# A change to a kernel

A Trainium2 kernel in Tile. Each change is traced through the code before it is run; then its result is given, and at the end why.

## The inputs

From the reference program:

~~~python
D_MODEL = 1024
BATCH = 1
SEQ = 128
DEPTH = 2
DEC_BATCH = 1
DEC_SEQ = 512
PAST_LEN = 128
GRID_W = 64
HEAD_DIM = 64
N_EVEN = (DEPTH + 1) // 2
N_ODD = DEPTH // 2
H_A = 8
Q_RANK = 256
KV_RANK = 128
NOPE_A = 64
ROPE_A = 32
V_A = 64
QK_A = NOPE_A + ROPE_A
H_B = 8
NA_ROWS = 8
NA_COLS = 16
H_C = 8
KV_C = 2
H_D = 8
KV_D = 2
SWA_HALF = 128
QBLOCK = 128
ROPE_THETA = 10000.0
EPS = 1e-6
NEG_INF = -1e30
EVEN_SPLITS = (Q_RANK, KV_RANK, ROPE_A, H_A * V_A, H_B * HEAD_DIM, H_B * HEAD_DIM, H_B * HEAD_DIM, H_B * HEAD_DIM)
EVEN_IN = sum(EVEN_SPLITS)
EVEN_MIX = H_A * V_A + H_B * HEAD_DIM
ODD_SPLITS = (H_C * HEAD_DIM, KV_C * HEAD_DIM, KV_C * HEAD_DIM, H_C * HEAD_DIM, H_D * HEAD_DIM, KV_D * HEAD_DIM, KV_D * HEAD_DIM, H_D * HEAD_DIM)
ODD_IN = sum(ODD_SPLITS)
ODD_MIX = H_C * HEAD_DIM + H_D * HEAD_DIM
kernel_name = 'hybrid_diffusion_prefix_trunk_step'
~~~

The reference program's inputs, by name, type and shape:

~~~text
x_prompt: float32 [1, 128, 1024]
x_sample: float32 [1, 512, 1024]
cache_mla_ckv: float32 [1, 1, 128, 128]
cache_mla_krope: float32 [1, 1, 128, 32]
cache_na_k: float32 [1, 1, 8, 128, 64]
cache_na_v: float32 [1, 1, 8, 128, 64]
cache_gqa_k: float32 [1, 1, 2, 128, 64]
cache_gqa_v: float32 [1, 1, 2, 128, 64]
cache_swa_k: float32 [1, 1, 2, 128, 64]
cache_swa_v: float32 [1, 1, 2, 128, 64]
c: float32 [1, 1024]
c_ctx: float32 [1024]
norm_g: float32 [2, 1024]
w_mod: float32 [2, 1024, 3072]
b_mod: float32 [2, 3072]
w_in_even: float32 [1, 1024, 2976]
mla_qa_g: float32 [1, 256]
w_q_up: float32 [1, 256, 768]
mla_kva_g: float32 [1, 128]
w_kv_up: float32 [1, 128, 1024]
mla_q_g: float32 [1, 96]
mla_k_g: float32 [1, 96]
na_q_g: float32 [1, 64]
na_k_g: float32 [1, 64]
na_rpb: float32 [1, 8, 15, 31]
w_out_even: float32 [1, 1024, 1024]
w_in_odd: float32 [1, 1024, 2560]
gqa_q_g: float32 [1, 64]
gqa_k_g: float32 [1, 64]
swa_q_g: float32 [1, 64]
swa_k_g: float32 [1, 64]
swa_sink: float32 [1, 8]
w_out_odd: float32 [1, 1024, 1024]
~~~

## The kernel

This version passes the check below. Parts that the changes do not touch are left out, as marked.

~~~python
from contextlib import ExitStack
import numpy as np
import concourse.bass as bass
import concourse.tile as tile
from concourse import mybir
from concourse._compat import with_exitstack
F32 = mybir.dt.float32
F32R = mybir.dt.float32r
AF = mybir.ActivationFunctionType
OP = mybir.AluOpType
AX = mybir.AxisListType
PSUM = bass.MemoryType.PSUM
DRAM = bass.MemoryType.DRAM
D = 1024
EPS = 1e-6
# ... lines 16 to 23 left out
NW, NRAW = 9, 4
# ... lines 25 to 28 left out
def trunk_kernel(ctx: ExitStack, tc: tile.TileContext, a: dict):
    nc = tc.nc
    V, S, G, T = nc.vector, nc.scalar, nc.gpsimd, nc.tensor
    dma = nc.sync.dma_start
    def pool(name, side="left", bufs=1, space=None):
        kw = dict(name=name, bufs=bufs, reuse_waits="tile")
        if space is not None:
            kw["space"] = space
        else:
            kw["side"] = side
        return tc.alloc_tile_pool(**kw)
    psum = pool("psum", space=PSUM)
    def ps_s():
        return psum.tile([128, 2, 512], F32, tag="S", name="ps_s", bufs=2)
    def ps_t():
        return psum.tile([128, 512], F32, tag="T", name="ps_t", bufs=4)
    def f32(ap):
        return ap.bitcast(F32)
    const = pool("const")
    wp = pool("wp")
# ... lines 49 to 58 left out
    dma(out=cT, in_=a["cT"])
    dma(out=cols, in_=a["cols"])
    dma(out=ident, in_=a["ident"])
    V.memset(sc, 0.0)
    ce = const.tile([128, 8, 2], F32, name="ce")
    S.activation(out=ce, in_=cT, func=AF.Exp, scale=-1.0)
    V.tensor_scalar(out=ce, in0=ce, scalar1=1.0, scalar2=None, op0=OP.add)
    V.reciprocal(out=ce, in_=ce)
    V.tensor_tensor(out=sc[:, :, 0:2], in0=cT, in1=ce, op=OP.mult)
    for l in range(2):
        V.tensor_scalar(out=bs1[:, 8 * l:8 * l + 8], in0=cols[:, C_B + 24 * l + 8:C_B + 24 * l + 16],
                        scalar1=1.0, scalar2=None, op0=OP.add)
    V.tensor_scalar(out=gcol[:, 0:1], in0=cols[:, C_NAQ:C_NAQ + 1], scalar1=-(64 ** -0.5), scalar2=None, op0=OP.mult)
    V.tensor_scalar(out=gcol[:, 1:2], in0=cols[:, C_NAK:C_NAK + 1], scalar1=1.0, scalar2=None, op0=OP.mult)
    V.tensor_scalar(out=gcol[:, 2:3], in0=cols[:, C_MQ:C_MQ + 1], scalar1=-(96 ** -0.5), scalar2=None, op0=OP.mult)
    V.tensor_scalar(out=gcol[:, 3:4], in0=cols[:, C_MK:C_MK + 1], scalar1=1.0, scalar2=None, op0=OP.mult)
    epsc = const.tile([128, 1], F32, name="epsc")
    V.memset(epsc, EPS)
    def rstd(p, ss, n, d, nm, bias=None):
        w = p.tile([128, n], F32, tag="rw" + nm, name="rw", bufs=2)
        y = p.tile([128, n], F32, tag="ry" + nm, name="ry", bufs=2)
        t = p.tile([128, n], F32, tag="rt" + nm, name="rt", bufs=2)
        S.activation(out=y, in_=ss, func=AF.Ln, scale=1.0 / d, bias=epsc if bias is None else bias)
        if bias is None:
            V.tensor_scalar(out=w, in0=ss, scalar1=-0.5 / d, scalar2=-0.5 * EPS, op0=OP.mult, op1=OP.add)
        else:
            V.tensor_scalar(out=w, in0=ss, scalar1=1.0 / d, scalar2=bias, op0=OP.mult, op1=OP.add)
            V.tensor_scalar(out=w, in0=w, scalar1=-0.5, scalar2=None, op0=OP.mult)
        hold["act"] = S.activation(out=y, in_=y, func=AF.Exp, scale=-0.5).ins
        if n == 1:
            V.scalar_tensor_tensor(out=t, in0=y, scalar=y, in1=w, op0=OP.mult, op1=OP.mult)
        else:
            V.tensor_tensor(out=t, in0=y, in1=y, op=OP.mult)
            V.tensor_tensor(out=t, in0=t, in1=w, op=OP.mult)
        V.scalar_tensor_tensor(out=y, in0=t, scalar=1.5, in1=y, op0=OP.add, op1=OP.mult)
        return y
    def seg(src, off, n, nseg=1, stride=0):
        X = src.shape[1]
# ... lines 97 to 121 left out
    st = {"load": 0, "conv": 0}
    def load_raw():
# ... lines 124 to 129 left out
        if NRAW <= i < 8:
            t = yBt.rearrange("p a n -> p (a n)")[:, 512 * (i - NRAW):512 * (i - NRAW) + 512]
        else:
            t = wp.tile([128, 512], F32, tag="raw", name="raw", bufs=NRAW)
        hold["raw"] = dma(out=t[:, 0:ns * n].rearrange("p (s n) -> p s n", s=ns), in_=f(k)).ins
        raws[i] = t
    hold = {}
    def split_w(dst_hi, dst_lo, src, i):
        S.activation(out=dst_hi, in_=src, func=AF.Copy)
        (V if i % 2 else G).tensor_tensor(out=dst_lo, in0=src, in1=f32(dst_hi), op=OP.subtract)
    def after(key, f):
        with tc.issue_after(hold[key]):
            f()
    wextra = []
    def wtile():
# ... lines 145 to 150 left out
        return wp.tile([128, 2, 512], F32R, tag="W", name="W", bufs=NW)
    def conv(odd=None):
        i = st["conv"]
        if i >= len(pieces):
            return
        st["conv"] += 1
        c, k = pieces[i]
        _, ns, n = chunks[c]
        w = ns * n
        t = wtile()
        r = raws.pop(i)
        split_w(t[:, 0, 0:w], t[:, 1, 0:w], r[:, 0:w], i if odd is None else odd)
        W[c, k] = t
        if i < 4:
            after("raw", load_raw)
        elif i >= 8:
            load_raw()
    PASS = ((0, 0), (0, 1), (1, 0))
    def wmod_load(p, l, c0s, n, bufs):
        t = p.tile([128, 8, len(c0s) * n], F32, tag="wm", name="wm", bufs=bufs)
        src = a["w_mod"]
        for i, c0 in enumerate(c0s):
            hold["wm"] = dma(out=t[:, :, i * n:(i + 1) * n],
                in_=bass.AP(tensor=src.tensor, offset=src.offset + l * D * 3 * D + c0,
                            ap=[[3 * D, 128], [128 * 3 * D, 8], [1, n]])).ins
# ... lines 176 to 181 left out
        S.activation(out=out, in_=ps[:, 0:n], func=AF.Copy)
    def mod_cols(p, ms, ps):
# ... lines 184 to 186 left out
        V.tensor_reduce(out=mc, in_=ps[:, 0:256].rearrange("p (u g v) -> p u v g", u=2, g=4)[:, :, 0:2], axis=AX.X, op=OP.add)
        return mc
    def mod_T(l, j, p, ms, ps):
        mc = mod_cols(p, ms, ps)
        V.tensor_scalar(out=modS[:, l, j, :], in0=mc[:, 0], scalar1=bs1[:, 8 * l + j:8 * l + j + 1],
                        scalar2=cols[:, C_G + 8 * l + j:C_G + 8 * l + j + 1], op0=OP.add, op1=OP.mult)
        V.tensor_scalar(out=modB[:, l, j, :], in0=mc[:, 1], scalar1=cols[:, C_B + 24 * l + j:C_B + 24 * l + j + 1],
                        scalar2=None, op0=OP.add)
    def mod_G(l, i, p, ms, ps):
        mc = mod_cols(p, ms, ps)
        for u in range(2):
            j = 2 * i + u
            V.tensor_scalar(out=modG[:, l, j, :], in0=mc[:, u],
                            scalar1=cols[:, C_B + 24 * l + 16 + j:C_B + 24 * l + 17 + j], scalar2=None, op0=OP.add)
    def gate_rows(l, p, which, tag=None):
        gb = p.tile([128, 1024], F32, tag=tag or "gb%d" % which, name="gb%d" % which, bufs=1)
        for h in range(2):
            ps = ps_t()
            for i in range(4):
                T.transpose(ps[:, 128 * i:128 * i + 128], modG[:, l, 4 * h + i, which:which + 1].to_broadcast([128, 128]),
# ... lines 207 to 209 left out
    def xrow(x, t, perm):
        if t == 4:
            return a["x_prompt"]
        src = a["x_sample"]
        if perm:
            return bass.AP(tensor=src.tensor, offset=src.offset + 16 * t * D, ap=[[D, 16], [64 * D, 8], [1, D]])
        return src[128 * t:128 * t + 128, :]
    def norm_rows(p, x):
        j = yBt.rearrange("p a n -> p (a n)")[:, 1536:2560]
        ss = p.tile([128, 1], F32, tag="nss", name="nss", bufs=2)
        S.activation(out=j, in_=x, func=AF.Square, accum_out=ss)
        r = rstd(p, ss, 1, D, "n")
        V.tensor_scalar(out=x, in0=x, scalar1=r, scalar2=None, op0=OP.mult)
    def h_evac(hT, l, j, n0, n, ps, p, v, mix=False):
        sc_, sh_ = modS[:, l, j, v:v + 1], modB[:, l, j, v:v + 1]
        hi, lo = hT[:, j, 0, n0:n0 + n], hT[:, j, 1, n0:n0 + n]
        hold["h"] = S.activation(out=hi, in_=ps, func=AF.Identity, scale=sc_, bias=sh_).ins
# ... lines 227 to 229 left out
        else:
            V.tensor_scalar(out=t, in0=ps, scalar1=sc_, scalar2=sh_, op0=OP.mult, op1=OP.add)
        (V if mix and j % 2 or l == 0 and j == 7 else G).tensor_tensor(out=lo, in0=t, in1=f32(hi), op=OP.subtract)
    def tok_units(hT, t, c, c0, c1, post, last):
        box = {}
        def unit(k0):
            def f():
                if k0 == 0:
                    box["ps"] = ps_t()
                ps = box["ps"]
# ... lines 240 to 243 left out
                if last:
                    conv()
                    conv()
# ... lines 247 to 250 left out
    def gate_units(hT, c, c0, dst, p, last, bufs=2):
        box = {}
        def unit(hf, k0):
            def f():
                if hf == 0 and k0 == 0:
                    box["g"] = dst()
                if k0 == 0:
                    box["ps"] = ps_t()
                ps, g = box["ps"], box["g"]
# ... lines 260 to 264 left out
                if last and hf == 1:
                    conv()
                    conv()
# ... lines 268 to 276 left out
    filler = []
    credit = [0.0]
    rest = [0]
    def fill(ns):
        credit[0] += ns
        while len(filler) > rest[0] and credit[0] > 0:
            c, f = filler.pop(0)
# ... lines 284 to 289 left out
    def emit(units):
        for _, f in units:
# ... lines 292 to 299 left out
    def softmax_fin(P, den, n, w):
        V.reciprocal(out=den, in_=den)
        G.tensor_tensor(out=P, in0=P, in1=den[:, :, None].to_broadcast([128, n, w]), op=OP.mult)
# ... lines 303 to 309 left out
    def band_pair(p, Q, KH, KL, Vt, nb, sink, y, g, perm, budget, mid=None, late=False, pre=None):
# ... lines 311 to 314 left out
        def scores(j):
# ... lines 316 to 329 left out
            if sink is not None and j < 4:
                n = w + 1
                G.tensor_copy(out=P[:, :, w:n], in_=sink[2][:, :, None])
            den = p.tile([128, 2], F32, tag="den", name="den", bufs=4)
            if j < 4:
                n0 = BANDS[j][3]
                for e in range(2):
                    V.tensor_tensor_reduce(out=P[:, e, 0:w], in0=s[:, e, 0:w], in1=nb[e][:, n0:n0 + w], scale=1.0,
                                           scalar=3e38 if sink is None else sink[e][1], op0=OP.add, op1=OP.min,
                                           accum_out=m[:, e:e + 1])
                src = P
            else:
                V.tensor_reduce(out=m, in_=s[:, :, 0:w], axis=AX.X, op=OP.min)
# ... lines 343 to 346 left out
            for e in range(2):
                S.activation(out=P[:, e, 0:n], in_=src[:, e, 0:n], func=AF.Exp, scale=-1.0, bias=m[:, e:e + 1],
                             accum_out=den[:, e:e + 1])
            if sink is not None and j == 4:
# ... lines 351 to 353 left out
                V.tensor_tensor(out=den, in0=den, in1=es, op=OP.add)
            if j < 4 and late:
                V.reciprocal(out=den, in_=den)
                G.tensor_copy(out=rden[:, j].rearrange("p (e d) -> p e d", e=2), in_=den[:, :, None].to_broadcast([128, 2, 64]))
# ... lines 358 to 363 left out
            else:
                G.tensor_tensor(out=P[:, :, 0:w], in0=P[:, :, 0:w], in1=den[:, :, None].to_broadcast([128, 2, w]),
# ... lines 366 to 393 left out
        def out():
            o = ps_t()
            parts = (("c", 0, 2, 0), ("c", 11, 2, 256), (0, 1, 2, 0), (1, 2, 3, 0), (2, 6, 3, 128), (3, 10, 2, 256))
            for i, (kc, i0, nj, q0) in enumerate(parts):
                for e in range(2):
                    T.matmul(o[64 * e:64 * e + 64, q0:q0 + 128 * nj], lhsT=Vt(kc, e),
                             rhs=PT[e][:, i0:i0 + 3 * (nj - 1) + 1:3, :], start=(i == 0), stop=(i == len(parts) - 1),
# ... lines 401 to 427 left out
    class Full:
        def __init__(self, p, npair, prep, score, Vt, y, gates, g0, perm, budget, tail=None):
            self.__dict__.update(locals())
            self.P, self.PT, self.Pp = {}, {}, {}
        def gate(self, i):
            return self.gates[self.g0 + i]
        def s_step(self, h, t):
# ... lines 435 to 440 left out
            V.tensor_reduce(out=m, in_=s[:, :, 0:320], axis=AX.XY, op=OP.min)
            S.activation(out=P.rearrange("p (u n) -> p u n", u=2), in_=s[:, :, 0:320], func=AF.Exp, scale=-1.0, bias=m,
                         accum_out=den)
# ... lines 444 to 446 left out
        def p_step(self, i):
# ... lines 448 to 454 left out
            V.tensor_reduce(out=m, in_=s[:, :, 0:128], axis=AX.X, op=OP.min)
            for e in range(2):
                S.activation(out=P[:, e, :], in_=s[:, e, 0:128], func=AF.Exp, scale=-1.0, bias=m[:, e:e + 1],
                             accum_out=den[:, e:e + 1])
# ... lines 459 to 523 left out
    def hi_lo(p, hi, lo, src, gain=None):
# ... lines 525 to 535 left out
    def lo_of(out, src, hi, gain=None):
# ... lines 537 to 546 left out
    def k_dup(K, e, dst, src, gain=None):
# ... lines 548 to 555 left out
    y0 = pool("y0", side="right")
# ... lines 557 to 559 left out
    yAt = y0.tile([128, 4, 640], F32, name="yAt")
    yBt = yBp.tile([128, 4, 640], F32, name="yBt")
    upraw = yAt.rearrange("p a n -> p (a n)")
    yA = [yAt[:, i, :] for i in range(4)]
    yB = [yBt[:, i, :] for i in range(4)]
# ... lines 565 to 577 left out
    for t in range(5):
        x = sp.tile([128, 1024], F32, name="x%d" % t)
        dma(out=x, in_=xrow(None, t, False))
# ... lines 581 to 613 left out
        src = ps.rearrange("p (i n) -> p i n", i=4)
# ... lines 615 to 625 left out
    def start_mod(q, ms):
# ... lines 627 to 630 left out
        V.tensor_reduce(out=mc, in_=pc.rearrange("p (u g v) -> p u v g", u=4, g=4)[:, :, 0:2], axis=AX.X, op=OP.add)
        for i in range(2):
            j = 2 * q + i
            V.tensor_scalar(out=modS[:, 0, j, :], in0=mc[:, i], scalar1=bs1[:, j:j + 1],
                            scalar2=cols[:, C_G + j:C_G + j + 1], op0=OP.add, op1=OP.mult)
            V.tensor_scalar(out=modB[:, 0, j, :], in0=mc[:, 2 + i], scalar1=cols[:, C_B + j:C_B + j + 1],
                            scalar2=None, op0=OP.add)
# ... lines 638 to 652 left out
    def start_hs(q, ms):
        start_mod(q, ms)
        for j in (2 * q, 2 * q + 1):
            start_h(j)
            after("h", conv)
# ... lines 658 to 666 left out
    for _ in range(NW - 8):
        conv()
# ... lines 669 to 677 left out
    for e in range(2):
        G.memset(f32(KLB[e])[64 - 64 * e:128 - 64 * e, :], 0.0)
    def brow(t, r0, n):
        dma(out=t, in_=bass.AP(tensor=rows.tensor, offset=rows.offset + r0, ap=[[0, 128], [1, n]]))
    for e in range(2):
        for h0 in (0, 64):
            dma(out=naK[h0:h0 + 64, e], in_=a["nakT"][64 * e:64 * e + 64])
    dma(out=naV, in_=a["nav"])
    dma(out=maskB, in_=a["maskB"])
# ... lines 687 to 691 left out
    def b_cache(p):
        kn = bp.tile([128, 128], F32, tag="kn", name="kn", bufs=1)
        hold["kn"] = G.tensor_tensor(out=kn, in0=qk[p][:, 4, 128:256], in1=nakrow, op=OP.mult).ins
        dma(out=a["new_na_k"][2 * p:2 * p + 2].rearrange("h t d -> t h d"),
            in_=kn.rearrange("t (h d) -> t h d", h=2))
        hold["nav"] = dma(out=a["new_na_v"][2 * p:2 * p + 2].rearrange("h t d -> t h d"),
                          in_=vv[p][:, 4, :].rearrange("t (h d) -> t h d", h=2)).ins
    def b_post(p):
        def f(t, ps):
# ... lines 701 to 703 left out
            sq = bp.tile([128, 256], F32, tag="sq", name="sq", bufs=2)
            S.activation(out=sq, in_=q, func=AF.Square)
            ss = bp.tile([128, 4], F32, tag="ss", name="ss", bufs=2)
            V.tensor_reduce(out=ss, in_=sq.rearrange("p (h d) -> p h d", h=4), axis=AX.X, op=OP.add)
            r = rstd(bp, ss, 4, 64, "b")
            qv = q.rearrange("p (h d) -> p h d", h=4)
            G.tensor_tensor(out=qv, in0=qv, in1=r[:, :, None].to_broadcast([128, 4, 64]), op=OP.mult)
# ... lines 711 to 739 left out
    def b_bias(p):
        nb = []
        for e in range(2):
            r = bp.tile([128, 384], F32, tag="rpb", name="rpb", bufs=2)
            dma(out=r, in_=a["rpbT"][2 * p + e])
            t = bp.tile([128, 1152], F32, tag="nb", name="nb", bufs=2)
            G.memset(t[:, 256:384], 0.0)
            G.memset(t[:, 768:896], 0.0)
            G.tensor_tensor(out=t[:, 0:256], in0=maskB[:, 0:256], in1=r[:, 0:256], op=OP.subtract)
            G.tensor_tensor(out=t[:, 384:768], in0=maskB[:, 256:640], in1=r, op=OP.subtract)
            G.tensor_tensor(out=t[:, 896:1152], in0=maskB[:, 640:896], in1=r[:, 128:384], op=OP.subtract)
# ... lines 751 to 753 left out
    kr = e0p.tile([128, 6, 32], F32, name="kr")
    lats = {}
    def e0_post(t, ps):
        j = bp.tile([128, 256], F32, tag="sq", name="sq", bufs=2)
        ss = e0p.tile([128, 2], F32, tag="ess2", name="ess2", bufs=2)
        S.activation(out=j, in_=ps[:, 0:256], func=AF.Square, scale=1.0 / 16, accum_out=ss[:, 0:1])
        S.activation(out=j[:, 0:128], in_=ps[:, 256:384], func=AF.Square, scale=128 ** -0.5, accum_out=ss[:, 1:2])
        S.activation(out=kr[:, t, :], in_=ps[:, 384:416], func=AF.Copy)
        r = rstd(e0p, ss, 2, 1, "l")
        l = e0p.tile([128, 384], F32, tag="lat", name="lat", bufs=5)
        V.scalar_tensor_tensor(out=l[:, 0:256], in0=ps[:, 0:256], scalar=r[:, 0:1], in1=erow[:, 0:256],
                               op0=OP.mult, op1=OP.mult)
        V.scalar_tensor_tensor(out=l[:, 256:384], in0=ps[:, 256:384], scalar=r[:, 1:2], in1=erow[:, 256:384],
                               op0=OP.mult, op1=OP.mult)
        if t == 4:
            dma(out=a["new_mla_ckv"], in_=l[:, 256:384])
            dma(out=a["new_mla_krope"], in_=kr[:, 4, :])
# ... lines 771 to 775 left out
    for z, t0, n in groups:
        S.activation(out=sq0[:, t0:t0 + n], in_=z[:, :, 0:256], func=AF.Square)
        V.tensor_reduce(out=ss0[:, 4 * t0:4 * (t0 + n)], in_=sq0[:, t0:t0 + n].rearrange("p t (h d) -> p (t h) d", d=64),
                        axis=AX.X, op=OP.add)
    for z, t0, n in groups:
        S.activation(out=vv[0][:, t0:t0 + n], in_=z[:, :, 256:384], func=AF.Copy)
    r0 = rstd(bp, ss0, 20, 64, "b0")
    hold0 = hold["act"]
    for z, t0, n in groups:
        holdn = V.tensor_tensor(out=qk[0][:, t0:t0 + n].rearrange("p t (h d) -> p t h d", d=64),
                        in0=z[:, :, 0:256].rearrange("p t (h d) -> p t h d", d=64),
                        in1=r0[:, 4 * t0:4 * (t0 + n)].rearrange("p (t h) -> p t h", h=4)[:, :, :, None].to_broadcast([128, n, 4, 64]),
                        op=OP.mult).ins
    b_cache(0)
    with tc.issue_after(hold["nav"]):
        brow(erow, R_QA, 384)
        dma(out=kr[:, 5, :], in_=a["krope_c"])
        dma(out=upraw[:, 0:1024], in_=a["w_kv_up"])
        for k in range(2):
            dma(out=upraw[:, 1024 + 768 * k:1792 + 768 * k], in_=a["w_q_up"][128 * k:128 * k + 128, :])
    for p in range(4):
        if p == 0:
            u = gate_units(hT, "BP%d" % p, 384, new_gB, bp, True)
            with tc.issue_after(holdn):
                emit(u[:-4])
            with tc.issue_after(hold0), tc.issue_after(holdn):
                emit(u[-4:])
        if p == 0:
            with tc.issue_after(hold["kn"]):
# ... lines 805 to 810 left out
        if p < 3:
            b_new(p + 1)
            for t in range(5):
                filler.extend(tok_units(hT, t, "BP%d" % (p + 1), 0, 384, b_post(p + 1), False))
        else:
            for t in range(5):
                filler.extend(tok_units(hT, t, "E0", 0, 416, e0_post, t == 4))
# ... lines 818 to 822 left out
        drain()
    bp.release()
    ga = pool("ga")
    at = pool("at")
    Aq = at.tile([128, 5, 8, 96], F32, name="Aq")
    Ak = at.tile([128, 6, 8, 96], F32, name="Ak")
    Av = at.tile([128, 6, 8, 64], F32, name="Av")
    ep = pool("ep")
    wq = ep.tile([128, 2, 2, 768], F32R, name="wq")
# ... lines 832 to 843 stand in the diff
    split_w(wkv[:, 0, :], wkv[:, 1, :], upraw[:, 0:1024], 0)
# ... lines 845 to 884 stand in the diff
            for k in range(2):
                for x, y in PASS:
                    T.matmul(ps[:, u, 0:384], lhsT=LT[:, x, 128 * k:128 * k + 128],
                             rhs=wq[:, k, y, 384 * u:384 * u + 384], start=(n == 0), stop=(n == 5))
                    n += 1
        sq = ep.tile([128, 8, 96], F32, tag="esq", name="esq", bufs=1)
# ... lines 891 to 899 stand in the diff
        if t == 4:
            G.tensor_tensor(out=x, in0=x, in1=cg, op=OP.mult)
            return
        m1 = ep.tile([128, 8, 32], F32, tag="qm1", name="qm1", bufs=1)
        m2 = ep.tile([128, 8, 32], F32, tag="qm2", name="qm2", bufs=1)
        G.tensor_tensor(out=m1, in0=x, in1=cg, op=OP.mult)
        for i in range(2):
            G.tensor_tensor(out=m2[:, :, 16 * i:16 * i + 16], in0=Aq[:, t, :, 80 - 16 * i:96 - 16 * i],
                            in1=tabs[:, 1, t, None, 16 * i:16 * i + 16].to_broadcast([128, 8, 16]), op=OP.mult)
        V.tensor_tensor(out=x, in0=m1, in1=m2, op=OP.add)
    def e_up(t):
        l = lats.pop(t)
        ps = ps_t()
# ... lines 913 to 942 stand in the diff
            split_y(p, yts[l, t], src, t, t + l)
        for t in range(5):
            for hf in range(2):
                box = {}
                def unit(u, t=t, hf=hf, box=box):
                    def f():
                        rows_, cs = slice(128 * t, 128 * t + 128), slice(512 * hf, 512 * hf + 512)
# ... lines 950 to 957 stand in the diff
                            k = EARLY[l][i]
                            for j, (x, y) in enumerate(PASS):
                                T.matmul(ps, lhsT=yts[l, t][:, i, x, :], rhs=W["WO%d%d" % (l, hf), k][:, y, :],
                                         start=(i == 0 and j == 0), stop=(i == 3 and j == 2))
                            if t == 4:
                                conv()
# ... lines 964 to 973 stand in the diff
    yts = {}
    def mod_units(p, l, what):
        out = []
        for i in range(4 if what == "gate" else 8):
            box = {}
            def ld(i=i, box=box):
                if what == "gate":
                    box["wm"] = wmod_load(p, l, (2048 + 256 * i,), 256, 2)
                else:
                    box["wm"] = wmod_load(p, l, (1024 + 128 * i, 128 * i), 128, 2)
            def mv(i=i, box=box):
                box["ms"] = p.tile([128, 256], F32, tag="ms", name="ms", bufs=2)
                matvec(box["wm"], 256, box["ms"], ps_t())
            def tr(i=i, box=box):
                (mod_G if what == "gate" else mod_T)(l, i, p, box["ms"], ps_t())
            out.append((ld, mv, tr))
        return out
    mods = mod_units(ap, 0, "gate") + mod_units(ap, 1, "ss") + mod_units(ap, 1, "gate")
    mods[0][0]()
    mods[1][0]()
    for i, (ld, mv, tr) in enumerate(mods):
# ... lines 995 to 998 left out
        filler += [(1000, f), (250, tr)]
    AK = {}
    gmq, gmk = gcol[:, 2:3], gcol[:, 3:4]
    def a_prep(h):
# ... lines 1003 to 1005 left out
        transposes(p1, [Ak[:, t, h, :] for t in range(4)])
# ... lines 1007 to 1010 left out
        transposes(p3, [Ak[:, 5, h, :], Ak[:, 4, h, :], Aq[:, 4, h, :]])
# ... lines 1012 to 1016 left out
        if t == 4:
            for i, (x, y) in enumerate(PASS):
                T.matmul(s, lhsT=t_[x][:, 1280:1408], rhs=t_[y][:, 640:768], start=(i == 0), stop=(i == 2))
            return
        for i, (x, y) in enumerate(PASS):
            for u in range(2):
                T.matmul(s[:, u, 0:320], lhsT=t_[x][:, 768 + 128 * t:896 + 128 * t], rhs=t_[y][:, 320 * u:320 * u + 320],
                         start=(i == 0), stop=(i == 2))
    gA_rows = {}
    def gate_unit(v):
# ... lines 1027 to 1033 stand in the diff
    filler.clear()
    for i in range(4):
        filler.extend([(BUDA, lambda: None)] + lead[2 * i:2 * i + 2])
    while mix or pu:
        filler.extend(mix[:1] + pu[:1] + mix[1:2] + pu[1:2])
        del mix[:2], pu[:2]
    Full(ap, 4, a_prep, a_score, lambda kc, h: Av[:, kc, h, :], yA, gA, 0, True, BUDA).run()
    drain()
    def late_chunk(l, ps, yt, hf, i, i0=0, c0=0, c1=512):
        k = LATE[l][i]
# ... lines 1044 to 1047 left out
        S.activation(out=yt[:, :, 0, :], in_=src[:, i0:i1, 0:128], func=AF.Copy)
        V.tensor_tensor(out=yt[:, :, 1, :], in0=src[:, i0:i1, 0:128], in1=f32(yt[:, :, 0, :]), op=OP.subtract)
    def out_proj(l, src, p, gbs, start, half, done, first=None):
# ... lines 1051 to 1058 left out
        def load(t):
            q = ldp if l or t % 2 == 0 else p
            xres[t] = q.tile([128, 1024], F32, tag="xres", name="xres", bufs=5 if l else 1)
            dma(out=xres[t], in_=parts[l][128 * t:128 * t + 128, :])
# ... lines 1063 to 1072 left out
        for t in range(5):
# ... lines 1074 to 1080 left out
            for hf, c0, c1 in steps:
# ... lines 1082 to 1089 left out
                cs = slice(512 * hf + c0, 512 * hf + c1)
                tmp = p.tile([128, c1 - c0], F32, tag="otmp%d" % (c1 - c0), name="otmp", bufs=2 if l else 1)
                V.tensor_tensor(out=tmp, in0=ps, in1=gbs[int(t == 4)][:, cs], op=OP.mult)
                V.tensor_tensor(out=xres[t][:, cs], in0=xres[t][:, cs], in1=tmp, op=OP.add)
                half(t, cs, xres[t])
            done(t, xres[t])
    ap.release()
    at.release()
    ga.release()
    yBp.release()
    ldp = pool("ld", side="right")
# ... lines 1101 to 1108 stand in the diff
    ropeO = cp1.tile([128, 2, 5, 64], F32, name="ropeO")
    orow = cp1.tile([128, 520], F32, name="orow")
    nsink = cp1.tile([128, 8], F32, name="nsink")
    qscale = cp1.tile([128, 1], F32, name="qscale")
    kvC = cp1.tile([128, 5, 256], F32, name="kvC")
    V.memset(qscale, -(64 ** -0.5))
    gC, gD = [], []
    def new_g(lst):
        def f():
# ... lines 1118 to 1121 left out
    def tables(i, eng=G):
        t = cp1.tile([128, 2, 5, 64], F32, tag="tab%d" % (i % 2), name="tab", bufs=1)
        for u in range(2):
            r0 = 128 * i + 64 * u
            eng.tensor_tensor(out=t[:, u], in0=ropeO[:, u], in1=orow[:, None, r0:r0 + 64].to_broadcast([128, 5, 64]),
                            op=OP.mult)
        otabs[i] = t
    def rope_o(m1, m2, x, n, t, tab):
        def tb(u, c0, c1):
            return tab[:, u, t, None, c0:c1].to_broadcast([128, n, c1 - c0])
        V.tensor_tensor(out=m1, in0=x, in1=tb(0, 0, 64), op=OP.mult)
        if t < 4:
            for i in range(2):
                V.tensor_tensor(out=m2[:, :, 32 * i:32 * i + 32], in0=x[:, :, 32 - 32 * i:64 - 32 * i],
                                in1=tb(1, 32 * i, 32 * i + 32), op=OP.mult)
    def norm_rope(t, ps, parts):
        n = sum(x[0] for x in parts)
        sq = cp1.tile([128, 6, 64], F32, tag="sq", name="sq", bufs=1)
        m1 = cp1.tile([128, 6, 64], F32, tag="m1", name="m1", bufs=1)
        m2 = cp1.tile([128, 6, 64], F32, tag="m2", name="m2", bufs=1)
        S.activation(out=sq[:, 0:n], in_=heads(ps[:, 0:64 * n]), func=AF.Square)
        h = 0
        for k, tab, _ in parts:
            rope_o(m1[:, h:h + k], m2[:, h:h + k], heads(ps[:, 64 * h:64 * (h + k)]), k, t, tab)
            h += k
        ss = cp1.tile([128, 8], F32, tag="ss", name="ss", bufs=2)
        V.tensor_reduce(out=ss[:, 0:n], in_=sq[:, 0:n], axis=AX.X, op=OP.add)
        r = rstd(cp1, ss[:, 0:n], n, 64, "o%d" % n)
        if t < 4:
            G.tensor_tensor(out=m1[:, 0:n], in0=m1[:, 0:n], in1=m2[:, 0:n], op=OP.add)
        h = 0
        for k, _, dst in parts:
            (G if k == 4 else V).tensor_tensor(out=dst, in0=m1[:, h:h + k],
                                               in1=r[:, h:h + k, None].to_broadcast([128, k, 64]), op=OP.mult)
# ... lines 1156 to 1160 left out
    def kv_out(kv, kname, vname):
        for nm, c0 in ((kname, 0), (vname, 128)):
            dma(out=a[nm].rearrange("h t d -> t h d"), in_=heads(kv[:, 4, c0:c0 + 128]))
# ... lines 1164 to 1175 left out
    def q_prep(src, i):
        Q = [cp.tile([128, 640], F32R, tag="Q", name="Q", bufs=4) for _ in range(2)]
# ... lines 1178 to 1184 left out
    def k_prep(kv, ctx_k, front):
        KH = [cp.tile([128, 896], F32R, tag="KH", name="KH", bufs=2) for _ in range(2)]
        KL = [cp.tile([128, 896], F32R, tag="KL", name="KL", bufs=2) for _ in range(2)]
# ... lines 1188 to 1199 left out
    qc = [new_qt(cp1, 2), new_qt(cp1, 2)]
    xns = {}
    def l1_start():
        dma(out=ropeO, in_=a["ropeO"])
        brow(orow, R_GQ, 520)
    def l1_half(t, cs, x):
        hf = cs.start // 512
# ... lines 1207 to 1209 left out
        r = S.activation(out=xns[t][0][:, cs], in_=x[:, cs], func=AF.Square, accum_out=xns[t][1][:, hf:hf + 1])
        if (t, hf) == (0, 1):
            hold["sq"] = r.ins
            after("sq", lambda: [conv(1) for _ in range(3)])
    def l1_norm(t, x):
        dma(out=x1[128 * t:128 * t + 128, :], in_=x)
        xn, ss2 = xns.pop(t)
        ss = op.tile([128, 1], F32, tag="nss", name="nss", bufs=2)
        V.tensor_tensor(out=ss, in0=ss2[:, 0:1], in1=ss2[:, 1:2], op=OP.add)
        r = rstd(op, ss, 1, D, "n")
        hold["xn"] = V.tensor_scalar(out=xn, in0=x, scalar1=r, scalar2=None, op0=OP.mult).ins
        if t == 0:
            with tc.issue_after(hold["xn"]), tc.issue_after(hold["act"]):
                for _ in range(4):
                    conv(1)
        if t == 1:
            def rows_():
# ... lines 1227 to 1229 left out
            after("xn", rows_)
# ... lines 1231 to 1254 left out
    after("h", lambda: [conv() for _ in range(8)])
    l1_c1(3)
    l1_c1(4)
    ldp.release()
    op.release()
    cp = pool("cp", side="right")
    yCt = yAt
# ... lines 1262 to 1264 left out
    dma(out=ctxk[:, 0, :], in_=a["gkT"])
    dma(out=ctxk[:, 1, :], in_=a["skT"])
    dma(out=ctxv[:, 0, :], in_=a["gv"])
    dma(out=ctxv[:, 1, :], in_=a["sv"])
    conv()
    wxc.release()
    for i in range(4):
        filler.extend(gate_units(hT1, "GC", 128 * i, new_g(gC), cp, i == 3))
    tables(3)
    for t in range(5):
        filler.extend(tok_units(hT1, t, "C2", 0, 512, cpost(qc[1], kvD, 0, 3, ("new_swa_k", "new_swa_v")), t == 4))
# ... lines 1276 to 1296 left out
    def c_half(i, budget, tail):
# ... lines 1298 to 1300 left out
        Full(c2, 2, prep, lambda h, t, s: c_score(4 * i + h, t, s), lambda kc, h: Vc(kc, 4 * i + h),
             [yCt[:, 2 * i + j, :] for j in range(2)], gC, 2 * i, False, budget, tail).run()
# ... lines 1303 to 1305 left out
    qd = [new_qt(cp, 1), new_qt(cp1, 2)]
    for t in range(5):
        filler.extend(tok_units(hT1, t, "D1", 0, 512, dpost(qd), t == 4))
    for i in range(NGD):
        filler.extend(gate_units(hT1, "GD", 128 * i, new_g(gD), cp, False))
    kd = []
    c_half(1, BUDC1, lambda: kd.extend(k_prep(kvD, ctxk[:, 1, :], True)))
    drain()
    KHd, KLd = kd
    maskD = new_qt(cp1, 2).rearrange("p t n -> p (t n)")[:, 0:1152]
    dma(out=maskD, in_=a["maskD"])
# ... lines 1317 to 1320 left out
    filler.extend(gu)
    yd, gD_rows, first = [], [], {}
    def d_start():
        drain()
        hp.release()
        wx2 = pool("wx2")
        y1d = pool("y1d")
        dp = pool("dp")
        wextra.append((wx2, "Wd", 3))
        yd.extend((y1d.tile([128, 4, 640], F32, name="yDt"), dp, y1d, wx2))
# ... lines 1331 to 1337 stand in the diff
            c0 = 64 * (p // 2)
            if kc == "c":
                return ctxv[:, 1, c0:c0 + 64]
            return kvD[:, 4 if kc == "p" else kc, 128 + c0:192 + c0]
        def mid(p=p):
            if p < 3:
                nxt.append(q_prep(qd[(p + 1) // 2], (p + 1) % 2))
                return
            yt = yd[2].tile([128, 3, 2, 128], F32R, name="yt0")
# ... lines 1347 to 1353 left out
            filler.extend([(1920, early(0)), (1920, early(1))])
# ... lines 1355 to 1357 left out
                  lambda c0, c1, p=p: yd[0][:, p, c0:c1], gD[p], False, BUDD if p else BUDD0, mid, True,
                  d_start if p == 0 else None)
    drain()
    yDt, dp, y1d, wx2 = yd
    dp.release()
    dp0.release()
    cp.release()
    ldp = pool("ld2")
    op = pool("op2")
# ... lines 1367 to 1373 stand in the diff
         ("new_swa_k", (2, 128, 64)), ("new_swa_v", (2, 128, 64))]
_SHAPES = [(1, 128, 1024), (1, 512, 1024), (1, 1, 128, 128), (1, 1, 128, 32), (1, 1, 8, 128, 64), (1, 1, 8, 128, 64),
           (1, 1, 2, 128, 64), (1, 1, 2, 128, 64), (1, 1, 2, 128, 64), (1, 1, 2, 128, 64)]
def _constants():
    out = {"ident": np.eye(128, dtype=np.float32)}
    def rope(rot, perm):
        quarter = rot // 4
        t = np.arange(512)
        inv = (10000.0 ** (-np.arange(quarter, dtype=np.float32) / np.float32(quarter))).astype(np.float32)
# ... lines 1383 to 1388 left out
        C = np.concatenate([c, c], -1).reshape(4, 128, rot)
        Z = np.concatenate([-s, s], -1).reshape(4, 128, rot)
        r = np.zeros((128, 2, 5, rot), np.float32)
# ... lines 1392 to 1398 left out
    for j, k0, n in ((3, 32, 256), (1, 0, 384), (0, 0, 256)):
        qc = 16 * j + q // 8
        kc = k0 + np.arange(n) // 8
        cs = np.clip(qc - 8, 0, 48)[:, None]
        mb.append((kc[None] >= cs) & (kc[None] < cs + 16))
# ... lines 1404 to 1409 left out
def kernel(**inputs):
# ... lines 1411 to 1417 left out
    A["x_sample"], A["x_prompt"] = i["x_sample"][0], i["x_prompt"][0]
# ... lines 1419 to 1438 left out
    A["ckvT"] = i["cache_mla_ckv"][0, 0].T
# ... lines 1440 to 1461 left out
    return tuple(r.results[0]["out_" + name].reshape(s) for (name, _), s in zip(_OUTS, _SHAPES))
~~~

## The check

Each version is built for the chip and then run in the instruction-level simulator with its race detector on. The run must end, and the outputs must be finite and agree with the reference within bounds. A version can fail by a data race, a semaphore race, a deadlock, NaN or inf, wrong values, a read of memory that it has not written, or a refusal by the build. The simulator fills memory that was never written with NaN and refuses most reads of bytes that still belong to an earlier tile. Tile gives a tile its slot at its first write; tiles of one tag take their slots in the order in which the code first writes them, while other ready work may be reordered; a deadlock over slots is found when the kernel is built.

## Change 1, to the kernel above

~~~diff
--- before.py
+++ after.py
@@ -832,12 +832,12 @@
     wkv = ep.tile([128, 2, 1024], F32R, name="wkv")
     ropeE = ep.tile([128, 2, 5, 32], F32, name="ropeE")
     tabs = ep.tile([128, 4, 5, 32], F32, name="tabs")
-    krow = ep.tile([128, 128], F32, name="krow")
+    krow = ep.tile([128, 8, 96], F32, tag="esq", name="krow", bufs=1).rearrange("p h d -> p (h d)")[:, 0:128]
     ckT = ep.tile([128, 128], F32, name="ckT")
     ck2 = ep.tile([128, 2, 128], F32R, name="ck2")
     dma(out=ropeE, in_=a["ropeE"])
     brow(krow, R_MQ, 128)
-    dma(out=ckT, in_=a["ckvT"])
+    hold["ck"] = dma(out=ckT, in_=a["ckvT"]).ins
     for i in range(4):
         base, r0 = ropeE[:, i % 2], (i // 2) * 64 + (i % 2) * 32
         G.tensor_tensor(out=tabs[:, i], in0=base, in1=krow[:, None, r0:r0 + 32].to_broadcast([128, 5, 32]), op=OP.mult)
@@ -845,40 +845,36 @@
     for k in range(2):
         split_w(wq[:, k, 0, :], wq[:, k, 1, :], upraw[:, 1024 + 768 * k:1792 + 768 * k], 1)
     hi_lo(ep, ck2[:, 0, :], ck2[:, 1, :], ckT)
-    krs = ep.tile([128, 6], F32, name="krs")
-    def e_rope_k(t):
-        j = ep.tile([128, 32], F32, tag="kj", name="kj", bufs=2)
-        S.activation(out=j, in_=kr[:, t, :], func=AF.Square, accum_out=krs[:, t:t + 1])
-        V.tensor_scalar(out=krs[:, t:t + 1], in0=krs[:, t:t + 1], scalar1=1.0 / 96, scalar2=EPS, op0=OP.mult, op1=OP.add)
-        rot = ep.tile([128, 32], F32, tag="rot", name="rot", bufs=2)
-        tt = min(t, 4)
-        V.tensor_tensor(out=rot, in0=kr[:, t, :], in1=tabs[:, 2, tt, :], op=OP.mult)
-        if t < 4:
-            m2 = ep.tile([128, 32], F32, tag="m2", name="m2", bufs=2)
-            V.tensor_tensor(out=m2[:, 0:16], in0=kr[:, t, 16:32], in1=tabs[:, 3, tt, 0:16], op=OP.mult)
-            V.tensor_tensor(out=m2[:, 16:32], in0=kr[:, t, 0:16], in1=tabs[:, 3, tt, 16:32], op=OP.mult)
-            V.tensor_tensor(out=rot, in0=rot, in1=m2, op=OP.add)
-        return rot
-    def e_kv(t, lhs):
+    kss = ep.tile([128, 6], F32, name="kss")
+    rot = ep.tile([128, 6, 32], F32, name="rot")
+    m2 = ep.tile([128, 8, 96], F32, tag="esq", name="m2", bufs=1).rearrange("p h d -> p (h d)")[:, 0:192].rearrange(
+        "p (t d) -> p t d", d=32)
+    S.activation(out=m2, in_=kr, func=AF.Square)
+    V.tensor_reduce(out=kss, in_=m2, axis=AX.X, op=OP.add)
+    V.tensor_tensor(out=rot[:, 0:5], in0=kr[:, 0:5], in1=tabs[:, 2], op=OP.mult)
+    V.tensor_tensor(out=rot[:, 5], in0=kr[:, 5], in1=tabs[:, 2, 4], op=OP.mult)
+    V.tensor_tensor(out=m2[:, 0:4, 0:16], in0=kr[:, 0:4, 16:32], in1=tabs[:, 3, 0:4, 0:16], op=OP.mult)
+    V.tensor_tensor(out=m2[:, 0:4, 16:32], in0=kr[:, 0:4, 0:16], in1=tabs[:, 3, 0:4, 16:32], op=OP.mult)
+    V.tensor_tensor(out=rot[:, 0:4], in0=rot[:, 0:4], in1=m2[:, 0:4], op=OP.add)
+    def e_kv(t, lhs, ss):
         ps = ps_s()
         for u in range(2):
             for i, (x, y) in enumerate(PASS):
                 hold["mm"] = T.matmul(ps[:, u, :], lhsT=lhs(x), rhs=wkv[:, y, 512 * u:512 * u + 512], start=(i == 0),
                                       stop=(i == 2)).ins
-        rot = e_rope_k(t)
         pv = ps.rearrange("p u (h x) -> p (u h) x", x=128)
+        sq = ep.tile([128, 8, 96], F32, tag="esq", name="esq", bufs=1)[:, :, 0:64]
+        S.activation(out=sq, in_=pv[:, :, 0:64], func=AF.Square)
         V.tensor_copy(Ak[:, t, :, 0:64], pv[:, :, 0:64])
         S.activation(out=Av[:, t], in_=pv[:, :, 64:128], func=AF.Copy)
-        sq = ep.tile([128, 8, 96], F32, tag="esq", name="esq", bufs=1)
-        S.activation(out=sq[:, :, 0:64], in_=pv[:, :, 0:64], func=AF.Square)
-        ss = ep.tile([128, 8], F32, tag="ess", name="ess", bufs=2)
-        V.tensor_reduce(out=ss, in_=sq[:, :, 0:64], axis=AX.X, op=OP.add)
-        r = rstd(ep, ss, 8, 96, "k", krs[:, t:t + 1])
+        V.tensor_reduce(out=ss, in_=sq, axis=AX.X, op=OP.add)
+        V.tensor_scalar(out=ss, in0=ss, scalar1=kss[:, t:t + 1], scalar2=None, op0=OP.add)
+    def e_k(t, r):
         rb = r[:, :, None]
         G.tensor_tensor(out=Ak[:, t, :, 0:64], in0=Ak[:, t, :, 0:64], in1=rb.to_broadcast([128, 8, 64]), op=OP.mult)
-        G.tensor_tensor(out=Ak[:, t, :, 64:96], in0=rot[:, None, :].to_broadcast([128, 8, 32]),
-                        in1=rb.to_broadcast([128, 8, 32]), op=OP.mult)
-    def e_q(t, LT):
+        hold["ak"] = G.tensor_tensor(out=Ak[:, t, :, 64:96], in0=rot[:, t, None, :].to_broadcast([128, 8, 32]),
+                                     in1=rb.to_broadcast([128, 8, 32]), op=OP.mult).ins
+    def e_q(t, LT, ss):
         ps = ps_s()
         for u in range(2):
             n = 0
@@ -891,9 +887,8 @@
         pq = ps[:, :, 0:384]
         S.activation(out=sq.rearrange("p (u h) d -> p u (h d)", u=2), in_=pq, func=AF.Square)
         S.activation(out=Aq[:, t].rearrange("p (u h) d -> p u (h d)", u=2), in_=pq, func=AF.Copy)
-        ss = ep.tile([128, 8], F32, tag="ess", name="ess", bufs=2)
         V.tensor_reduce(out=ss, in_=sq, axis=AX.X, op=OP.add)
-        r = rstd(ep, ss, 8, 96, "q")
+    def e_q_end(t, r):
         V.tensor_tensor(out=Aq[:, t], in0=Aq[:, t], in1=r[:, :, None].to_broadcast([128, 8, 96]), op=OP.mult)
         x = Aq[:, t, :, 64:96]
         cg = tabs[:, 0, t, None, :].to_broadcast([128, 8, 32])
@@ -913,30 +908,39 @@
         transposes(ps, [l[:, 128 * i:128 * i + 128] for i in range(3)])
         LT = ep.tile([128, 2, 384], F32R, tag="LT", name="LT", bufs=1)
         hi_lo(ep, LT[:, 0, :], LT[:, 1, :], ps[:, 0:384])
-        e_q(t, LT)
-        e_kv(t, lambda x: LT[:, x, 256:384])
+        ss = ep.tile([128, 16], F32, tag="ess", name="ess", bufs=2)
+        e_q(t, LT, ss[:, 0:8])
+        e_kv(t, lambda x: LT[:, x, 256:384], ss[:, 8:16])
+        r = rstd(ep, ss, 16, 96, "e")
+        e_q_end(t, r[:, 0:8])
+        e_k(t, r[:, 8:16])
     for i in range(3):
         filler.extend(gate_units(hT, "GA", 128 * i, new_gA, ep, False, 1))
-    e_kv(5, lambda x: ck2[:, x, :])
+    ss5 = ep.tile([128, 8], F32, name="ss5")
+    e_kv(5, lambda x: ck2[:, x, :], ss5)
+    e_k(5, rstd(ep, ss5, 8, 96, "f"))
     for t in range(5):
         e_up(t)
         fill(EFILL)
     drain()
     tail = gate_units(hT, "GA", 384, new_gA, ep, False, 1)
     after("mm", lambda: emit(tail))
-    after("act", lambda: [conv() for _ in range(8)])
+    after("ak", lambda: after("act", lambda: [conv() for _ in range(8)]))
     ep.release()
     e0p.release()
     hp.release()
     ap = pool("ap")
     partd = pool("partd", space=DRAM)
     parts = [partd.tile([640, 1024], F32, name="part%d" % l) for l in range(2)]
+    with tc.issue_after(hold["ck"]):
+        dma(out=parts[0][0:512, :], in_=a["x_sample"])
+        dma(out=parts[0][512:640, :], in_=a["x_prompt"])
     def split_y(p, yt, src, t, i):
         r = S.activation(out=yt[:, :, 0, :], in_=src[:, :, 128 * t:128 * t + 128], func=AF.Copy).ins
         (V if i % 2 else G).tensor_tensor(out=yt[:, :, 1, :], in0=src[:, :, 128 * t:128 * t + 128],
                                           in1=f32(yt[:, :, 0, :]), op=OP.subtract)
         return r
-    def part_units(l, src, p, gates, xin):
+    def part_units(l, src, p, gates):
         out = []
         def split(t):
             yts[l, t] = p.tile([128, 4, 2, 128], F32R, tag="ytp", name="ytp", bufs=1)
@@ -950,8 +954,6 @@
                         if u == 0:
                             if hf == 0 and (l, t) not in yts:
                                 split(t)
-                            box["x"] = p.tile([128, 512], F32, tag="xb", name="xb", bufs=1)
-                            dma(out=box["x"], in_=xin(t)[:, cs])
                             box["ps"] = ps_t()
                         ps = box["ps"]
                         for i in (2 * u, 2 * u + 1):
@@ -964,10 +966,9 @@
                         if u == 1:
                             c = p.tile([128, 512], F32, tag="part", name="part", bufs=2)
                             V.tensor_tensor(out=c, in0=ps, in1=gates[int(t == 4)][:, cs], op=OP.mult)
-                            V.tensor_tensor(out=c, in0=c, in1=box["x"], op=OP.add)
                             if hf == 1 and t < 4:
                                 split(t + 1)
-                            dma(out=parts[l][rows_, cs], in_=c)
+                            G.dma_start(out=parts[l][rows_, cs], in_=c, accum_op=OP.add)
                     return f
                 out += [(1280, unit(0)), (1280, unit(1))]
         return out
@@ -1027,7 +1028,7 @@
         def f():
             gA_rows[v] = gate_rows(0, ap, v, "gb")
         return (900, f)
-    pu = part_units(0, yBt, ap, gA_rows, lambda t: xrow(None, t, False))
+    pu = part_units(0, yBt, ap, gA_rows)
     pu = [gate_unit(0)] + pu[:16] + [gate_unit(1)] + pu[16:]
     mix = filler[8:]
     lead = filler[:8]
@@ -1101,8 +1102,7 @@
     cp1 = pool("cp1")
     hp = pool("hT1")
     hT1 = hp.tile([128, 8, 2, 640], F32R, name="hT1")
-    x1d = pool("x1d", space=DRAM)
-    x1 = x1d.tile([640, 1024], F32, name="x1")
+    x1 = parts[1]
     wxc = pool("wxc")
     wextra.append((wxc, "Wc", 7))
     op = pool("op")
@@ -1331,7 +1331,7 @@
         gD_rows.extend(gate_rows(1, y1d, v) for v in range(2))
         for _ in range(3):
             conv()
-        filler.extend(part_units(1, yCt, dp, gD_rows, lambda t: x1[128 * t:128 * t + 128, :]))
+        filler.extend(part_units(1, yCt, dp, gD_rows))
     for p in range(4):
         rest[0] = 4 if p == 3 else 0
         def Vt(kc, e, p=p):
@@ -1367,7 +1367,7 @@
     def l1_out(t, cs, x):
         dma(out=a["y_prompt"][:, cs] if t == 4 else a["y_sample"][128 * t:128 * t + 128, cs], in_=x[:, cs])
     out_proj(1, yDt, op, gD_rows, lambda: None, l1_out, lambda t, x: None, first)
-    for p in (op, ldp, y1d, wx2, cp1, y0, x1d, partd, wp, const, psum):
+    for p in (op, ldp, y1d, wx2, cp1, y0, partd, wp, const, psum):
         p.release()
 _OUTS = [("y_prompt", (128, 1024)), ("y_sample", (512, 1024)), ("new_mla_ckv", (128, 128)), ("new_mla_krope", (128, 32)),
          ("new_na_k", (8, 128, 64)), ("new_na_v", (8, 128, 64)), ("new_gqa_k", (2, 128, 64)), ("new_gqa_v", (2, 128, 64)),
~~~

### Trace

1. The hunks in order.
 - `krow` becomes a 128-column view of a tile in pool `ep`, tag "esq", bufs=1. `hold["ck"]` keeps the ckvT DMA.
 - `e_rope_k` and `krs` go. Batched `kss` [128,6], `rot` [128,6,32] and `m2` (view of an "esq" tile) come. `e_kv` takes `ss` and no longer normalises; `e_k` scales Ak and sets `hold["ak"]`.
 - `e_q` splits into `e_q` and `e_q_end`. `e_up` allocates "ess" [128,16] and calls one `rstd` with n=16. `ss5` serves t=5.
 - The eight convs after the tail get a second edge, to "ak".
 - `parts[0]` is prefilled from x_sample and x_prompt. `part_units` loses `xin`, tile "xb" and the add, and stores with `G.dma_start(..., accum_op=OP.add)`.
 - `x1` becomes `parts[1]`; pool `x1d` and its release go.

2. Tag "esq" has one slot. First writes in code order are krow (`brow`), m2 (Square of kr), the `e_kv(5)` sq, then for each t the e_q sq and the e_kv sq. Can any first write wait on something behind itself? krow's readers are the four G products into `tabs`, all traced before m2's write and needing only `ropeE` and krow. m2's last reader is `V.tensor_tensor(out=rot[:, 0:4], in0=rot[:, 0:4], in1=m2[:, 0:4], op=OP.add)`, traced before `e_kv(5)`. That add needs tabs[:, 2] and tabs[:, 3], both produced by krow's readers. Each sq ends at its own reduce. The chain runs forward only, so there is no slot cycle.

3. Bytes in m2. The view is columns 0:192 as 6×32, and the Square writes all 192. `kss` reduces [128,6,32] to [128,6]. V then overwrites m2[:, 0:4, 0:16] and 16:32. These overwrites follow the reduce, and Tile tracks the WAR. m2[:, 0:4] is full before the final add. No unwritten byte of the [128,8,96] slot is read: krow uses 0:128, each kv sq reads back only its 0:64 heads, and the e_q sq writes 768.

4. kr must be complete for t=0..5. `S.activation(out=kr[:, t, :], ...)` in `e0_post` writes 0..4, and `dma(out=kr[:, 5, :], in_=a["krope_c"])` writes 5. The E0 units precede the `drain()` before `bp.release()`. Every slice therefore has a writer earlier in the program.

5. Rope by hand. For t=0 the old code gave rot = kr·tabs2[0] + swapped halves·tabs3[0]; the new slices do the same for rows 0..3. Row 4 comes from `rot[:, 0:5]` with tabs[:, 2] index 4 and gets no second term, as `t < 4` had it. Row 5 uses `tabs[:, 2, 4]`, equal to the old min(5,4). Shapes are [128,5,32] and [128,32] on both sides.

6. Norm. The old argument of Ln was ss/96 + (Σkr²/96 + EPS). The new ss is Σk² + kss, with scale 1/96 and bias epsc, which gives the same value. w was −0.5·(that sum); now it is −0.5/96·ss − 0.5·EPS, the same again. The q half had d=96 with no bias, so sharing one call at n=16 is exact in formula. Columns 0:8 are written by e_q's reduce and 8:16 by e_kv's reduce then the in-place add, both before the `rstd`. For t=5, `rstd(ep, ss5, 8, 96, "f")` comes after `e_kv(5,...)`.

7. Operands and names. `scalar1=kss[:, t:t+1]` is a [128,1] fp32 pointer scalar at partition 0, as is ss, so the quadrants match. `r[:, 0:8]` is then indexed `[:, :, None]`; None on an AP, not just a tile, is already used in `r0[...].rearrange(...)[:, :, :, None]`. The local m2 in `e_q_end` shadows the outer one, which has no later reader. G touches only Ak, rot, r, Aq and tabs, all SBUF; the PSUM reads stay on V and S.

8. Space in `ep`, raw bytes per partition. Removed: krow 512, krs 24, kj 256, rot 256, m2 256, rstd tags "k" and "q" 384; total 1688. Added: kss 24, rot 768, ss5 32, ess +64, "e" 384, "f" 192; total 1464. Raw bytes shrink by 224, and "xb" frees 2048 in `ap` and `dp`. Rounding per tile does not favour the new list over the old one, which held more tiles.

9. Edges. `after("ak", lambda: after("act", ...))` puts the convs' G instructions after e_k(4)'s last product and the S ones after the last `rstd`'s Exp. Both targets are traced earlier, so every edge points backward. Nested issue_after already stands in the `hold0`/`holdn` block.

10. Prefill. `parts[0][0:512]` takes x_sample, [512,1024], and 512:640 takes x_prompt, [128,1024]. The removed `xrow(None, t, False)` gave rows 128t..128t+127, or the prompt at t=4, so each row lands where its addend was due. Both DMAs are on sync, the queue of `hold["ck"]`.

11. Accumulate. Trip t=0, hf=0: c = ps·gate into rows 0:128, columns 0:512. Last trip: rows 512:640, columns 512:1024. Each region is added once. The Trainium skill's DMA page puts accumulate during DMA on the GpSimd queue only, and here it is on G with fp32 on both sides and no cast.
 That page also warns that an accumulate loses a write landing between its read and write. Is the prefill ordered before it? The destination is a Tile DRAM tile whose rows the sync DMA writes, so overlapping writes make a WAW dependency and a semaphore wait. Regions of different accumulates are disjoint. The load `dma(out=xres[t], in_=parts[l][...])` is a tracked RAW after them. c's two slots free on the G DMA's completion.

12. G is in-order; can the new DMA block something it needs? It waits for V's product and the prefill. V's product needs ps, gates and a slot freed by an earlier G DMA. That goes forward only.

13. x1 = parts[1]. `dma(out=x1[128 * t:128 * t + 128, :], in_=x)` in `l1_norm` writes whole rows before `d_start` queues layer 1's units. The sum is x1 + c, then `out_proj(1)` reads it. No printed line reads x1 after the adds; the only printed read was the removed lambda.
 Lifetimes now overlap: parts[1] rows are written while parts[0] rows are still loaded for later t. Do both share one tag at bufs=1? They carry names part0 and part1 and no tag. Whether a name makes the tag is the question. Five `x%d` tiles in `sp` have the same form, and `yd.extend((y1d.tile(..., name="yDt"), ...` has no variable to take a tag from, which points to the name. The printed lines show no shared tag.

14. SWDGE needs its descriptor scratch in SBUF. The builder's construction lies in left-out lines; the DMA has 128 rows of 2 KiB, which is small. Nothing printed shows the scratch disabled.

15. Weighing. The arithmetic, slot chain, shapes and edges close. The riskiest new access is the accumulating store over bytes prefilled by another queue, closed by the tracked write on `parts[l][rows_, cs]`. What remains is builder-side: the keyword and the scratch. No fault follows from the printed lines, so the forecast is a pass.

Verdict before the run: it passes the check (chance of passing: 80 in 100).

### Result

The version passed the check. It also gave the right result on a Trainium2 chip.

## Why change 1 passed

A near version produced NaN or inf:

~~~text
NonfiniteError: part0_3451 has 131072 nan elements, 100%
~~~

From that version to this one (the hunks that bear on the fault; 9 others are left out):

~~~diff
--- before.py
+++ after.py
@@ -833,10 +833,10 @@
     ropeE = ep.tile([128, 2, 5, 32], F32, name="ropeE")
     tabs = ep.tile([128, 4, 5, 32], F32, name="tabs")
-    krow = ep.tile([128, 128], F32, name="krow")
+    krow = ep.tile([128, 8, 96], F32, tag="esq", name="krow", bufs=1).rearrange("p h d -> p (h d)")[:, 0:128]
     ckT = ep.tile([128, 128], F32, name="ckT")
     ck2 = ep.tile([128, 2, 128], F32R, name="ck2")
     dma(out=ropeE, in_=a["ropeE"])
     brow(krow, R_MQ, 128)
-    dma(out=ckT, in_=a["ckvT"])
+    hold["ck"] = dma(out=ckT, in_=a["ckvT"]).ins
     for i in range(4):
         base, r0 = ropeE[:, i % 2], (i // 2) * 64 + (i % 2) * 32
@@ -932,4 +933,7 @@
     partd = pool("partd", space=DRAM)
     parts = [partd.tile([640, 1024], F32, name="part%d" % l) for l in range(2)]
+    with tc.issue_after(hold["ck"]):
+        dma(out=parts[0][0:512, :], in_=a["x_sample"])
+        dma(out=parts[0][512:640, :], in_=a["x_prompt"])
     def split_y(p, yt, src, t, i):
         r = S.activation(out=yt[:, :, 0, :], in_=src[:, :, 128 * t:128 * t + 128], func=AF.Copy).ins
@@ -1099,6 +1103,5 @@
     hp = pool("hT1")
     hT1 = hp.tile([128, 8, 2, 640], F32R, name="hT1")
-    x1d = pool("x1d", space=DRAM)
-    x1 = x1d.tile([640, 1024], F32, name="x1")
+    x1 = parts[1]
     wxc = pool("wxc")
     wextra.append((wxc, "Wc", 7))
~~~

The easiest place to break is `G.dma_start(out=parts[l][rows_, cs], in_=c, accum_op=OP.add)`: the store now reads its destination, so every row needs a written addend first. For layer 0, the two DMAs under `tc.issue_after(hold["ck"])` put `a["x_sample"]` in rows 0:512 and `a["x_prompt"]` in 512:640, all 640 rows. For layer 1, `x1 = parts[1]` makes the whole-row writes in `l1_norm` that addend.

The near version lacks both. None of the hunks shown, which are those that bear on the fault, touches the accumulating store, so it had that store already, with `x1` in a separate DRAM tile and no prefill. The simulator fills unwritten memory with NaN, and NaN plus a product stays NaN. The message names `part0` and 131072 elements, which is 128 × 1024. One accumulate covers 128 × 512 = 65536, so the access reported is likely the load `in_=parts[l][128 * t:128 * t + 128, :]` in `out_proj`, not the add itself. `part1` would have failed the same way later (not run).

The add must also follow the prefill. The Trainium skill's DMA page says a plain write landing inside an accumulate's read and write is lost, and that the semaphore must be waited for. Tile derives that wait from the overlapping writes to one tile. The rule on unwritten memory comes from the stated check.

The trace in hindsight. Steps 10, 11 and 13 decided it: the prefill's rows, the ordered accumulate and `x1` as `parts[1]`. Together they cover the hole that the near run fell into, though the trace spoke of ordering more than of never-written bytes.

No step's conclusion is found false. Step 7's list of what G touches is too short: G also writes `m1` and `m2` in `e_q_end` and reads `krow` and `ropeE`, but these are SBUF tiles too, so its point stands. The byte sums recount: 1688 removed, 1464 added, 224 less; the accumulates tile 640 × 1024 once.

Step 13 guessed that `name` gives each part its own tag, and step 14 left the SWDGE scratch to left-out lines. The pass and the chip run show that neither breaks this kernel, without showing how the builder decides tags. Step 4 rests partly on left-out filler lines.

To carry over. When a plain store plus an add becomes an accumulating DMA, check that every destination row is written with the addend beforehand, for each layer, and that the add waits for that write.
